# A change to a kernel

A Trainium2 kernel in raw Bass. Each change is traced through the code before it is run; then its result is given, and at the end why.

## The inputs

From the reference program:

~~~python
D_MODEL = 1024
BATCH = 1
SEQ = 128
DEPTH = 2
DEC_BATCH = 1
DEC_SEQ = 512
PAST_LEN = 128
GRID_W = 64
ML_HEADS = 4
ML_HEAD_DIM = 128
ML_WIDTH = ML_HEADS * ML_HEAD_DIM
ML_CHUNK = 64
CV_WIDTH = 512
CV_TAPS = 3
NA_HEADS = 8
NA_HEAD_DIM = 64
NA_WIDTH = NA_HEADS * NA_HEAD_DIM
NA_WIN_ROWS = 8
NA_WIN_COLS = 16
NA_QBLOCK = 16
NA_KBAND = 32
N_BRANCH = 3
N_EXPERTS = 16
EC_CAPACITY_FACTOR = 2
MOE_FF = 1024
ROPE_BASE = 10000.0
NORM_EPS = 1e-6
PROJ_SIZES = (ML_WIDTH, ML_WIDTH, ML_WIDTH, ML_WIDTH, 2 * ML_HEADS, 2 * ML_HEADS,
              CV_WIDTH, CV_WIDTH, CV_WIDTH, NA_WIDTH, NA_WIDTH, NA_WIDTH, N_BRANCH * D_MODEL)
PROJ_WIDTH = sum(PROJ_SIZES)
kernel_name = 'hybrid_mlstm_conv_natten_ec_diffusion_step'
~~~

The reference program's inputs, by name, type and shape:

~~~text
x_prompt: float32 [1, 128, 1024]
x_sample: float32 [1, 512, 1024]
c: float32 [1, 1024]
cache_ctx_k: float32 [1, 2, 128, 8, 64]
cache_ctx_v: float32 [1, 2, 128, 8, 64]
state_mlstm_c: float32 [1, 2, 2, 4, 128, 128]
state_mlstm_n: float32 [1, 2, 2, 4, 128]
state_mlstm_m: float32 [1, 2, 2, 4]
c_ctx: float32 [1024]
ada_w: float32 [2, 1024, 6144]
ada_b: float32 [2, 6144]
norm1_g: float32 [2, 1024]
norm2_g: float32 [2, 1024]
w_in: float32 [2, 1024, 8208]
b_in: float32 [2, 8208]
ml_fbias: float32 [2, 2, 4]
ml_out_g: float32 [2, 512]
cv_w: float32 [2, 3, 512]
na_q_g: float32 [2, 64]
na_k_g: float32 [2, 64]
na_rpb: float32 [2, 8, 15, 31]
w_pa: float32 [2, 512, 1024]
w_pb: float32 [2, 512, 1024]
w_pc: float32 [2, 512, 1024]
w_o: float32 [2, 1024, 1024]
w_router: float32 [2, 1024, 16]
w_gate: float32 [2, 16, 1024, 1024]
w_up: float32 [2, 16, 1024, 1024]
w_down: float32 [2, 16, 1024, 1024]
~~~

## The kernel

This version passes the check below. Parts that the changes do not touch are left out, as marked.

~~~python
import concourse.bass as bass
from concourse import mybir
# ... lines 3 to 8 stand in the diff
P = 128
D = 1024
KD = D // P
DEPTH = 2
TP, TS = 128, 512
T = TP + TS
HALF = T // 2
NTILE = T // P
# ... lines 17 to 20 left out
WB = 512
KB = WB // P
NBLK, QB, KBAND = 4, 16, 32
NE, FF = 16, 1024
CAP_P, CAP_S = 2 * TP // NE, 2 * TS // NE
CAP = CAP_S + CAP_P
NPAIR = NE // 2
# ... lines 28 to 33 left out
C_CB, C_CC, C_CH = 2064, 2576, 3088
C_NQ, C_NK, C_NV, C_GT = 3600, 4112, 4624, 5136
PROJ = C_GT + 3 * D
# ... lines 37 to 39 left out
NPRM = Q_BV + 2 * WB
B_MQ, B_MK, B_MO, B_CB, B_CC, B_CH, B_NQ, B_NK, B_GT = 0, 4, 12, 16, 20, 24, 28, 32, 40
K_ID, K_ONE, K_BLK, K_ROT, K_COS, K_SIN = 0, 128, 256, 384, 512, 1024
# ... lines 43 to 55 stand in the diff
class Signal:
    def __init__(self, sem, per_layer, unit=1):
        self.sem, self.per_layer, self.unit = sem, per_layer, unit
    def at(self, l, k):
        return self.sem, (l * self.per_layer + k) * self.unit
# ... lines 61 to 73 stand in the diff
        par = sb("par", [P, NPRM])
        rowpar = sb("rowpar", [8, 4])
        silu_c = sb("silu_c", [P, KD, 2])
        mod = sb("mod", [P, 48, 2])
        a1 = sb("a1", [P, KD, 2])
        a2 = sb("a2", [P, KD, 2])
        eps = sb("eps", [P, 1])
        acol = sb("acol", [P, 2, NTILE, 8])
        wr = sb("wr", [P, KD, NE])
        wg16 = sb("wg16", [P, KD, 16])
        gq = sb("gq", [P, 1])
        rbias = sb("rbias", [8, 1])
        wend = sb("wend", [P, 8])
# ... lines 87 to 99 stand in the diff
            return a.rearrange("p (%s) -> p %s" % (" ".join(names), " ".join(names)),
                               **{c: s for c, s in zip(names, shape)})
        ident = cst[:, K_ID:K_ID + P]
        ones = cst[:, K_ONE:K_ONE + P]
        blkones = cst[:, K_BLK:K_BLK + P]
        rotate = cst[:, K_ROT:K_ROT + P]
        cosT = cst[:, K_COS:K_COS + TS]
        sinT = cst[:, K_SIN:K_SIN + TS]
# ... lines 108 to 113 stand in the diff
        y_cv = view(Y_TOP - 2 * KB * T, KB, T)
        mq = view(0, HM, T)
        mk = view(2560, HM, T)
        mv = view(5120, NTILE, WB)
# ... lines 118 to 141 left out
        cks = view(NA_C, KB, P)
# ... lines 143 to 145 left out
        assert NA_C + 2560 <= Y_TOP - KB * T
        cc_t = view(5120, KB, T)
        u_pad = view(7680, T + 4)
        conv_t = view(8324, T)
# ... lines 150 to 181 stand in the diff
        x_sq = signal("x_sq", 2 * KD)
        x_ss = signal("x_ss", 2)
        x_root = signal("x_root", 2)
# ... lines 185 to 247 left out
        pick_ready = signal("pick_ready", NPAIR)
        gated_ready = signal("gated_ready", NPAIR)
        scat_ps = signal("scat_ps", NPAIR)
        scat_ready = signal("scat_ready", NPAIR)
        gather_ps = signal("gather_ps", 3 * NPAIR)
        xg_ready = signal("xg_ready", 3 * NPAIR)
        up_ps = signal("up_ps", 2 * NE)
        silu_ready = signal("silu_ready", 2 * NE)
# ... lines 256 to 261 stand in the diff
        pe_passed = semaphore("pe_passed")
        dve_passed = semaphore("dve_passed")
        pool_passed = semaphore("pool_passed")
# ... lines 265 to 278 left out
        U_CV = unit("cv", 3 * KB)
        U_MG = unit("mg", 2 * 3 * KD)
        U_WO = unit("dve", KD)
# ... lines 282 to 290 left out
        def bank(u):
            return 2 * (u % 4)
# ... lines 293 to 301 left out
        SEG = [(0, TP), (TP, T)]
        steps = [(g, hd, d) for g in range(2) for hd in range(HM) for d in range(2)]
        e_before = [0]
        for g, _, _ in steps:
            e_before.append(e_before[-1] + (4 if g else 1))
        def stiles(g, d):
            if g == 0:
                return [(0, 0, P)]
            if d == 0:
# ... lines 311 to 316 stand in the diff
            def load(l, q, src, i=None, j=None):
                s = (q if i is None else j) % NSLOT
                before = l * SLOT_LAYER[s] + slot_uses(q)
                if i is not None:
                    before = before + i * (PAIR_CHUNKS // NSLOT)
                sp.wait_ge(slot_used[s], before + 1)
# ... lines 323 to 350 stand in the diff
            pool.dma_start(cst[:, :], const).then_inc(start_in, 16)
            pool.dma_start(silu_c[:, :, :], cond.rearrange("(k p) c -> p k c", p=P)).then_inc(start_in, 16)
            with pool.Fori(0, DEPTH) as l:
# ... lines 354 to 361 left out
                pool.sem_inc(pool_passed, 1)
                pool.dma_start(new_m[l, 0:HM, :], rowM[0:HM, 0, TP - 1:TP]).then_inc(state_out.sem, 16)
                pool.dma_start(new_m[l, HM:8, :], rowM[HM:8, 1, 0:1]).then_inc(state_out.sem, 16)
                pool.wait_ge(*state_copied.at(l, 8))
                pool.sem_inc(pool_passed, 1)
                pool.dma_start(new_cn[l, :, :, :].rearrange("g d v -> d g v"), cout).then_inc(state_out.sem, 16)
                pool.wait_ge(*h_done.at(l, 16))
                pool.sem_inc(pool_passed, 1)
                pool.dma_start(cks[:, :, :], ckT[l, :, :].rearrange("(j p) t -> p j t", p=P)).then_inc(ctx_in.sem, 16)
                pool.dma_start(cvs, cv[l, :, :]).then_inc(ctx_in.sem, 16)
                for t in range(NTILE):
                    pool.wait_ge(*nv_staged.at(l, t + 1))
                    pool.sem_inc(pool_passed, 1)
                    if t == 0:
                        pool.wait_ge(*head_normed.at(l, 12))
                        pool.sem_inc(pool_passed, 1)
# ... lines 378 to 386 left out
                pool.sem_inc(pool_passed, 1)
# ... lines 388 to 400 left out
                for s in range(8):
# ... lines 402 to 408 left out
                    if 1 <= s <= 6:
                        pool.wait_ge(*score_max.at(l, s + 2))
                        pool.sem_inc(pool_passed, 1)
                        bias_load(s + 1)
                    if s in (3, 5):
                        pool.wait_ge(*att_ps.at(l, (s - 1) // 2 + 1))
                        pool.sem_inc(pool_passed, 1)
# ... lines 416 to 424 left out
        def _(pe):
            def chunk(l, q, n, i=None, j=None):
                s = (q if i is None else j) % NSLOT
                before = l * SLOT_LAYER[s] + slot_uses(q)
                if i is not None:
                    before = before + i * (PAIR_CHUNKS // NSLOT)
                pe.wait_ge(slot_landed[s], (before + 1) * 16)
                return s, ring[:, s, :].rearrange("p (k n) -> p k n", n=n)
# ... lines 433 to 435 left out
            def tile_unit(l, u, weights, acts, nk):
                free_unit(l, u)
                for half in range(2):
                    for k in range(nk):
                        last = pe.matmul(ps[:, bank(u) + half, 0:HALF], weights(k),
# ... lines 441 to 464 stand in the diff
                    pe.wait_ge(*emptied(l, u0 - HM + i))
                    pe.matmul(ps[:, bank(u0 + i), :], rotate, src[:, i, TP:T], start=True, stop=True)\
                        .then_inc(unit_full.sem, 1)
            def head_sums(l, u0, n0, lhs, tmp):
                for i in range(KB):
# ... lines 470 to 483 stand in the diff
                    for half in range(2):
                        last = pe.matmul(ps[:, 2 + half, 0:HALF], ones, h[:, k, half * HALF:(half + 1) * HALF],
                                         start=(k == 0), stop=(k == KD - 1))
                last.then_inc(x_ss.sem, 1)
            def mlstm(l):
                def scores(s):
# ... lines 490 to 493 left out
                    lo, hi = SEG[g]
# ... lines 495 to 498 left out
                def broadcasts(s):
                    g, hd, d = steps[s]
                    lo, hi = SEG[g]
# ... lines 502 to 508 left out
                def sums(s):
                    g, hd, d = steps[s]
                    lo, hi = SEG[g]
# ... lines 512 to 552 left out
            def attention(l):
# ... lines 554 to 572 left out
                def outputs(s):
# ... lines 574 to 576 left out
                    def turn(a):
                        r = 4 * s + a
                        pe.wait_ge(*prob_ready.at(l, r + 1))
                        if r >= 2:
                            pe.wait_ge(*probT_ready.at(l, r - 1))
                        for i in range(nt):
                            last = pe.transpose(ps[:, 4 + r % 2, i * P:(i + 1) * P],
                                                prob[:, s % 2, a, i * P:(i + 1) * P], ident)
                        last.then_inc(probT_ps.sem, 1)
# ... lines 586 to 606 left out
                    for a in range(4):
                        if a < 3:
                            turn(a + 1)
# ... lines 610 to 612 left out
                for s in range(10):
                    if s == 2:
                        pe.wait_ge(*ctx_in.at(l, 2))
                    scores(s)
                    if s:
# ... lines 618 to 631 stand in the diff
                        pe.wait_ge(*yml_ready.at(l, KB))
                    if b == 1:
# ... lines 634 to 655 stand in the diff
                for t in range(NTILE):
                    for k in range(KD):
                        last = pe.matmul(ps[:, 0, t * NE:(t + 1) * NE], h[:, k, t * P:(t + 1) * P], wr[:, k, :],
                                         start=(k == 0), stop=(k == KD - 1))
                last.then_inc(logit_ps.sem, 1)
                for n in range(2 * NTILE):
# ... lines 662 to 673 left out
                pe.sem_inc(pe_passed, 1)
# ... lines 675 to 678 left out
            def experts(l, i):
                n = l * NPAIR + i
                pe.wait_ge(pick_ready.sem, n + 1)
                for dt in range(KD):
                    out = ps[:, dt // 3, (dt % 3) * 2 * CAP:(dt % 3 + 1) * 2 * CAP]\
                        .rearrange("p (e c) -> p e c", e=2)
                    for t in range(1, NTILE):
                        last = pe.matmul(out[:, :, 0:CAP_S], h_tok[:, t, dt * P:(dt + 1) * P],
                                         pick_s[:, t - 1, :, :], start=(t == 1), stop=(t == NTILE - 1))
                    last = pe.matmul(out[:, :, CAP_S:CAP], h_tok[:, 0, dt * P:(dt + 1) * P],
                                     pick_p[:, :, 0:CAP_P], start=True, stop=True)
# ... lines 690 to 692 left out
                for t in range(NTILE - 1):
                    pe.transpose(ps[:, 7, t * P:(t + 1) * P],
# ... lines 695 to 733 stand in the diff
                    q = 7 if dt % 2 == 0 else 5
                    if dt >= 2:
                        pe.wait_ge(x_added.sem, KD * n + dt - 1)
                    pe.matmul(ps[:, b, :], y_s[:, dt * P:(dt + 1) * P], scat_s, start=True, stop=True)
                    pe.matmul(ps[:, q, 0:TP], y_p[0:64, dt * P:(dt + 1) * P], scat_p[0:64, :],
                              start=True, stop=True).then_inc(spread_ps.sem, 1)
# ... lines 740 to 750 stand in the diff
                rope_rows(l, U_RQ, mq, 0)
                project(l, R_MK, U_MK)
                rope_rows(l, U_RK, mk, HM)
                project_tokens(l, R_MV, U_MV)
# ... lines 755 to 765 left out
                pe.sem_inc(pe_passed, 1)
# ... lines 767 to 782 left out
                pe.wait_ge(*emptied(l, U_NV + NTILE - 1))
# ... lines 784 to 794 left out
                pe.sem_inc(pe_passed, 1)
# ... lines 796 to 798 left out
        def _(act):
# ... lines 800 to 831 left out
            def head_roots(l, u0, tmp, scale):
                for i in range(KB):
                    empty(l, u0 + i, tmp[:, i, :], eps[:, :], ACT.Sqrt, scale)
                    act.drain()
                    act.sem_inc(root_ready.sem, 1)
            def mlstm(l):
                for s, (g, hd, d) in enumerate(steps):
# ... lines 839 to 848 left out
                    lo, hi = SEG[g]
# ... lines 850 to 893 left out
            act.wait_ge(start_in, 48)
            act.activation(silu_c[:, :, :], silu_c[:, :, :], ACT.Silu).then_inc(cond_ready, 1)
# ... lines 896 to 901 stand in the diff
                    empty(l, U_MQ + i, mq[:, i, :], bcol(B_MQ + i))
                for i in range(HM):
# ... lines 904 to 919 left out
                for u0, us, b0, dst in ((U_NQ, U_SQ, B_NQ, nq), (U_NK, U_SK, B_NK, nk)):
# ... lines 921 to 926 left out
                    if dst is nk:
                        act.wait_ge(*head_normed.at(l, HM + KB))
# ... lines 929 to 942 left out
                act.activation(aff[:, :, :], aff[:, :, :], ACT.Exp).then_inc(logit_exp.sem, 1)
                for n in range(2 * NTILE):
                    t, half = n // 2, n % 2
                    act.wait_ge(*tok_ps.at(l, n + 1))
                    act.activation(h_tok[:, t, half * 512:(half + 1) * 512], ps[:, 4 + n % 4, :], ACT.Copy)\
                        .then_inc(tok_copied.sem, 1)
                with act.Fori(0, NPAIR) as i:
                    n = l * NPAIR + i
# ... lines 951 to 964 stand in the diff
                                           ps[0:CAP_S, half, :], ACT.Copy)
                            act.activation(y_p[32 * e:32 * e + CAP_P, half * 512:(half + 1) * 512],
                                           ps[CAP_S:CAP, half, :], ACT.Copy).then_inc(down_copied.sem, 1)
                act.wait_ge(*layer_x.at(l, 1))
        @block.vector
        def _(dve):
            def root_x(l, r):
# ... lines 972 to 974 left out
                for k in range(KD):
                    dve.tensor_tensor(h[:, k, :], x[:, k, :], rstd[:, :], ALU.mult).then_inc(x_normed.sem, 1)
            def rope(l, u0, dst):
                for i in range(HM):
                    dve.wait_ge(*unit_full.at(l, u0 + i + 1))
                    dve.tensor_tensor(rope_tmp, ps[:, bank(u0 + i), :], sinT, ALU.mult).then_inc(dve_emptied.sem, 1)
                    dve.tensor_tensor(dst[:, i, TP:T], dst[:, i, TP:T], cosT, ALU.mult)
                    dve.drain()
                    dve.tensor_tensor(dst[:, i, TP:T], dst[:, i, TP:T], rope_tmp, ALU.add).then_inc(roped.sem, 1)
# ... lines 984 to 1015 left out
            def mlstm(l):
                def weights(s):
                    g, hd, d = steps[s]
                    lo, hi = SEG[g]
# ... lines 1020 to 1043 left out
                def divide(s):
                    g, hd, d = steps[s]
                    lo, hi = SEG[g]
# ... lines 1047 to 1056 left out
                    if d == 0:
                        dve.tensor_tensor(y_ml[:, hd, lo:hi], ps[:, 6, 0:n], e, ALU.mult).then_inc(h_done.sem, 1)
# ... lines 1059 to 1087 left out
            def attention(l):
                def maxima(s):
# ... lines 1090 to 1095 left out
                    for a in range(4):
                        dve.wait_ge(*score_ps.at(l, 4 * s + a + 1))
                        dve.sem_inc(dve_passed, 1)
# ... lines 1099 to 1104 left out
                def scale(s):
# ... lines 1106 to 1109 left out
                    for a in range(4):
                        dve.tensor_scalar(prob[:, s % 2, a, 0:w], prob[:, s % 2, a, 0:w], rs[:, s % 2, a:a + 1],
                                          None, ALU.mult).then_inc(prob_ready.sem, 1)
                def copy_out(nb):
                    dve.wait_ge(*att_ps.at(l, nb + 1))
                    src = ps[:, 6 + nb % 2, :].rearrange("p (j q) -> p j q", j=KB)
                    if nb == 0:
                        dve.tensor_copy(y_na[:, :, 0:TP], src).then_inc(att_copied.sem, 1)
# ... lines 1118 to 1130 left out
            def convolution(l):
# ... lines 1132 to 1135 left out
                for i in range(KB):
                    dve.wait_ge(*emptied(l, U_CV + 3 * i))
                    u = U_CV + 3 * i + 1
                    dve.wait_ge(*unit_full.at(l, u + 1))
                    dve.scalar_tensor_tensor(cols(conv_t), pair_ps(u), par[:, Q_BIN + B_CH + i:Q_BIN + B_CH + i + 1],
                                             cols(cc_t[:, i, :]), ALU.add, ALU.mult).then_inc(dve_emptied.sem, 1)
# ... lines 1142 to 1157 left out
                    dve.scalar_tensor_tensor(cols(y_cv[:, i, :]), pair_ps(u),
                                             par[:, Q_BIN + B_CB + i:Q_BIN + B_CB + i + 1], cols(conv_t),
                                             ALU.add, ALU.mult).then_inc(dve_emptied.sem, 1)
                    dve.drain()
                    dve.sem_inc(conv_done.sem, 1)
            def merge(l):
                for i in range(3 * KD):
                    dt = i % KD
                    dve.wait_ge(*emptied(l, U_MG + 2 * i))
                    dve.wait_ge(*unit_full.at(l, U_MG + 2 * i + 2))
# ... lines 1168 to 1174 left out
                    dve.sem_inc(merged_ready.sem, 1)
            def mix_in(l):
# ... lines 1177 to 1187 left out
                dve.sem_inc(x_mixed.sem, KD)
            def route(l):
# ... lines 1190 to 1200 left out
                dve.tensor_tensor(aff[:, :, :], aff[:, :, :], smax[:, :, None].to_broadcast([P, NTILE, NE]),
                                  ALU.mult).then_inc(aff_ready.sem, 1)
# ... lines 1203 to 1222 left out
                dve.tensor_scalar(pos_r[0:NE, :], pos_r[0:NE, :], -1.0, None, ALU.add).then_inc(pos_ready.sem, 1)
# ... lines 1224 to 1228 left out
            def experts(l, i):
# ... lines 1230 to 1234 left out
                pos_p = posT[:, 0, bass.ds(2 * i, 2)][:, :, None].to_broadcast(con)
                aff_p = aff[:, 0, bass.ds(2 * i, 2)][:, :, None].to_broadcast(con)
                dve.tensor_tensor(pick_s[:, :, :, :], iota[:, None, None, :].to_broadcast(lat), pos_s, ALU.is_equal)
                dve.tensor_tensor(pick_p[:, :, :], iota[:, None, 0:32].to_broadcast(con), pos_p, ALU.is_equal)\
                    .then_inc(pick_ready.sem, 1)
                dve.drain()
                dve.tensor_tensor(gated_s[:, :, :, :], pick_s[:, :, :, :], aff_s, ALU.mult)
                dve.tensor_tensor(gated_p[:, :, :], pick_p[:, :, :], aff_p, ALU.mult).then_inc(gated_ready.sem, 1)
# ... lines 1243 to 1256 stand in the diff
                    q = 7 if dt % 2 == 0 else 5
                    dve.scalar_tensor_tensor(x[:, dt, TP:T], ps[:, b, :], mod[:, 40 + dt, 1:2], x[:, dt, TP:T],
                                             ALU.mult, ALU.add)
                    dve.scalar_tensor_tensor(x[:, dt, 0:TP], ps[:, q, 0:TP], mod[:, 40 + dt, 0:1], x[:, dt, 0:TP],
                                             ALU.mult, ALU.add).then_inc(x_added.sem, 1)
# ... lines 1262 to 1264 left out
            with dve.Fori(0, DEPTH) as l:
                dve.wait_ge(*params_in.at(l, 5))
                dve.wait_ge(*mod_ps.at(l, 1))
# ... lines 1268 to 1271 left out
                for a, c, g in ((a1, 8, Q_G1), (a2, 32, Q_G2)):
                    dve.scalar_tensor_tensor(a[:, :, :], mod[:, c:c + 8, :], 1.0,
                                             par[:, g:g + 8][:, :, None].to_broadcast([P, 8, 2]),
                                             ALU.add, ALU.mult).then_inc(scale_ready.sem, 1)
# ... lines 1276 to 1290 left out
                for t in range(NTILE):
# ... lines 1292 to 1296 left out
                    dve.sem_inc(nv_staged.sem, 1)
# ... lines 1298 to 1300 left out
                dve.sem_inc(bias_zeroed.sem, 1)
# ... lines 1302 to 1309 left out
                dve.sem_inc(layer_x.sem, 1)
# ... lines 1311 to 1316 left out
    half = 32
# ... lines 1318 to 1382 left out
        aps.append(nc.dram_tensor(n, v.shape, mybir.dt.from_np(v.dtype), kind="ExternalInput").ap())
# ... lines 1384 to 1396 left out
~~~

## The check

Each version is built for the chip and then run in the instruction-level simulator with its race detector on. The run must end, and the outputs must be finite and agree with the reference within bounds. A version can fail by a data race, a semaphore race, a deadlock, NaN or inf, wrong values, a read of memory that it has not written, or a refusal by the build. The simulator fills memory that was never written with NaN and refuses most reads of bytes that still belong to an earlier tile. The race detector takes semaphore waits and drains, with what follows from them, as order. Queue order serves between TensorE's matmuls and transposes, except in the row-tile case below; on another engine it does not order a compute instruction's write after an earlier compute instruction's read, whatever the distance. It also counts as data races, when nothing orders them, two engines on one PSUM bank and 32-partition quadrant, reads included; two matmuls from different row tiles of one tiling mode into one bank and quadrant; and two Pool instructions in which different Q7 cores both read or both write the same 16 partitions, the cores being counted from each operand's start partition. A wait on an engine's compute instruction covers its earlier compute instructions. Most reads of SBUF or PSUM bytes last written under another tensor's name are refused, padding included.

## Change 1, to the kernel above

~~~diff
--- before.py
+++ after.py
@@ -3,6 +3,7 @@
 from contextlib import ExitStack
 import numpy as np
 F32 = mybir.dt.float32
+F32R = mybir.dt.float32r
 ALU = mybir.AluOpType
 ACT = mybir.ActivationFunctionType
 AX = mybir.AxisListType
@@ -43,13 +44,17 @@
 K_TRI, K_MASK, K_IOTA = 1536, 1792, 1920
 NCONST = 1984
 NSLOT = 4
-ADA_CHUNKS = 6 * D // 512
-(R_MQ, R_MK, R_MV, R_MO, R_NQ, R_NK, R_NV, R_CC, R_CH, R_CB) = range(ADA_CHUNKS, ADA_CHUNKS + 10)
-R_MERGE = R_CB + 1
-R_O = R_MERGE + 9
-R_END = R_O + 2
+CHUNK = 2048
+CC = CHUNK // KD
+ADA_CHUNKS = 6 * D // CC
+(R_MQ, R_MK, R_MV, R_MO, R_NQ, R_NK, R_NV) = range(ADA_CHUNKS, ADA_CHUNKS + 14, 2)
+R_CONV = R_NV + 2
+R_MERGE = R_CONV + 6
+R_O = R_MERGE + 18
+R_END = R_O + 4
 R_EXP = -(-R_END // NSLOT) * NSLOT
-PAIR_CHUNKS = 12
+EXP_CHUNKS = 12
+PAIR_CHUNKS = 2 * EXP_CHUNKS
 def slot_uses(q):
     return sum(1 for c in range(q % NSLOT, q, NSLOT) if c < R_END or c >= R_EXP)
 SLOT_LAYER = [slot_uses(R_EXP + NPAIR * PAIR_CHUNKS + s) for s in range(NSLOT)]
@@ -61,13 +66,15 @@
 def step_program(nc, xT, cond, const, prm, rowp, biasT, ckT, cv, c0, ada_w, w_in, w_pa, w_pb, w_pc,
                  w_o, w_router, w_gate, w_up, w_down, yT, new_k, new_v, new_cn, new_m, nv_dram):
     with ExitStack() as ctx:
-        def sb(name, shape):
-            return ctx.enter_context(nc.sbuf_tensor(name, shape, F32))
+        def sb(name, shape, dtype=F32):
+            return ctx.enter_context(nc.sbuf_tensor(name, shape, dtype))
         def signal(name, per_layer, unit=1):
             return Signal(ctx.enter_context(nc.semaphore(name)), per_layer, unit)
         def semaphore(name):
             return ctx.enter_context(nc.semaphore(name))
-        ring = sb("ring", [P, NSLOT, 4096])
+        ring = sb("ring", [P, NSLOT, CHUNK])
+        w_hi = sb("w_hi", [P, 2, CHUNK], F32R)
+        w_lo = sb("w_lo", [P, 2, CHUNK], F32R)
         x = sb("x", [P, KD, T])
         h = sb("h", [P, KD, T])
         cst = sb("cst", [P, NCONST])
@@ -87,13 +94,21 @@
         mx = sb("mx", [P, 2, 4])
         rs = sb("rs", [P, 2, 4])
         rstd = sb("rstd", [P, T])
-        ARENA = 21760
-        arena = sb("arena", [P, ARENA])
+        ARENA, FF_WORDS = 21760, 13312
+        arena_space = ExitStack()
+        arena = arena_space.enter_context(nc.sbuf_tensor("arena", [P, ARENA], F32))
+        arena_space.close()
+        arena_ff = sb("arena_ff", [P, FF_WORDS])
+        xg_hi = sb("xg_hi", [P, KD, 2, CAP], F32R)
+        xg_lo = sb("xg_lo", [P, KD, 2, CAP], F32R)
+        act_hi = sb("act_hi", [P, 2, KD, CAP], F32R)
+        act_lo = sb("act_lo", [P, 2, KD, CAP], F32R)
+        ctx.enter_context(nc.sbuf_tensor("arena_rest", [P, ARENA - FF_WORDS - 4 * 2 * KD * CAP], F32))
         ps = ctx.enter_context(nc.psum_tensor("ps", [P, 8, 512], F32))
-        def view(at, *shape):
+        def view(at, *shape, store=arena, size=ARENA):
             n = int(np.prod(shape))
-            assert at + n <= ARENA
-            a = arena[:, at:at + n]
+            assert at + n <= size
+            a = store[:, at:at + n]
             if len(shape) == 1:
                 return a
             names = "abcd"[:len(shape)]
@@ -108,6 +123,7 @@
         iota = cst[:, K_IOTA:K_IOTA + CAP_S]
         def tri(d):
             return cst[:, K_TRI + d * P:K_TRI + (d + 1) * P]
+        mod_row = view(0, 2, 512)[0:2, :, :]
         Y_TOP = ARENA - KB * T
         y_ml = view(Y_TOP, KB, T)
         y_na = view(Y_TOP - KB * T, KB, T)
@@ -150,32 +166,35 @@
         merged = view(0, KD, T)
         gate_t = view(9728, 2, T)
         prod_t = view(11008, T)
-        h_tok = view(0, NTILE, D)
-        aff = view(5120, NTILE, NE)
-        posT = view(5200, NTILE, NE)
-        smax = view(5280, NTILE)
-        affT = view(5312, T)
-        work = view(5952, T)
-        mask_r = view(6592, T)
-        pos_r = view(7232, T)
-        top8 = view(7872, 8)
-        pick_s = view(7936, NTILE - 1, 2, CAP_S)
-        pick_p = view(8448, 2, 32)
-        gated_s = view(8512, NTILE - 1, 2, CAP_S)
-        gated_p = view(9024, 2, 32)
-        scat_s = view(9088, TS)
-        scat_p = view(9600, TP)
-        xg = view(9728, KD, 2, CAP)
-        act_t = view(11008, 2, KD, CAP)
-        silu_t = view(12288, 2, 4, CAP)
-        y_s = view(12928, D)
-        y_p = view(13952, D)
+        def ff(at, *shape):
+            return view(at, *shape, store=arena_ff, size=FF_WORDS)
+        h_tok = ff(0, NTILE, D)
+        aff = ff(5120, NTILE, NE)
+        posT = ff(5200, NTILE, NE)
+        smax = ff(5280, NTILE)
+        affT = ff(5312, T)
+        work = ff(5952, T)
+        mask_r = ff(6592, T)
+        pos_r = ff(7232, T)
+        top8 = ff(7872, 8)
+        pick_s = ff(7936, NTILE - 1, 2, CAP_S)
+        pick_p = ff(8448, 2, 32)
+        gated_s = ff(8512, NTILE - 1, 2, CAP_S)
+        gated_p = ff(9024, 2, 32)
+        scat_s = ff(9088, TS)
+        scat_p = ff(9600, TP)
+        silu_t = ff(9728, 512)
+        y_s = ff(10240, D)
+        y_p = ff(11264, D)
+        act_row = ff(12288, 2, 512)
         slot_landed = [semaphore(f"slot{s}_landed") for s in range(NSLOT)]
         slot_used = [semaphore(f"slot{s}_used") for s in range(NSLOT)]
         start_in = semaphore("start_in")
         cond_ready = semaphore("cond_ready")
         consts_set = semaphore("consts_set")
         params_in = signal("params_in", 5, 16)
+        mod_row_ps = signal("mod_row_ps", ADA_CHUNKS // 2)
+        mod_row_copied = signal("mod_row_copied", ADA_CHUNKS // 2)
         mod_ps = signal("mod_ps", 1)
         mod_ready = signal("mod_ready", 1)
         scale_ready = signal("scale_ready", 2)
@@ -256,6 +275,12 @@
         act_ready = signal("act_ready", 2 * NE)
         down_ps = signal("down_ps", 2 * NE)
         down_copied = signal("down_copied", 2 * NE)
+        actT_ps = signal("actT_ps", 2 * NE)
+        actT_hi = signal("actT_hi", 2 * NE)
+        actT_ready = signal("actT_ready", 2 * NE)
+        xg_hi_ready = signal("xg_hi_ready", 3 * NPAIR)
+        hi_ready = semaphore("hi_ready")
+        half_used = [semaphore(f"split{b}_used") for b in range(2)]
         spread_ps = signal("spread_ps", KD * NPAIR)
         x_added = signal("x_added", KD * NPAIR)
         stored = semaphore("stored")
@@ -311,6 +336,8 @@
                 return [(i, i * P, TS) for i in range(4)]
             return [(i, 0, (i + 1) * P) for i in (3, 2, 1, 0)]
         asteps = [(None, 0), (None, 1)] + [(n, g) for n in range(NBLK) for g in range(2)]
+        expert_chunks = [(w, kh, nh) for nh in range(2) for w in (w_gate, w_up) for kh in range(2)] + \
+                        [(w_down, kh, nh) for kh in range(2) for nh in range(2)]
         block = ctx.enter_context(nc.Block())
         @block.sync
         def _(sp):
@@ -323,28 +350,34 @@
                 n = src.shape[2]
                 dst = ring[:, s, :].rearrange("p (k n) -> p k n", n=n)
                 sp.dma_start(dst, src).then_inc(slot_landed[s], 16)
-            def rows_of(w, c, n=512):
+            def rows_of(w, c, n=CC):
                 return w.rearrange("(k p) n -> p k n", p=P)[:, :, c:c + n]
             with sp.Fori(0, DEPTH) as l:
                 ada_l = ada_w[l, :, :]
                 win_l = w_in[l, :, :]
                 for q in range(ADA_CHUNKS):
-                    load(l, q, rows_of(ada_l, 512 * q))
+                    load(l, q, rows_of(ada_l, CC * q))
                 for q, c in ((R_MQ, C_MQ), (R_MK, C_MK), (R_MV, C_MV), (R_MO, C_MO), (R_NQ, C_NQ),
-                             (R_NK, C_NK), (R_NV, C_NV), (R_CC, C_CC), (R_CH, C_CH), (R_CB, C_CB)):
-                    load(l, q, rows_of(win_l, c))
+                             (R_NK, C_NK), (R_NV, C_NV)):
+                    for j in range(2):
+                        load(l, q + j, rows_of(win_l, c + CC * j))
+                for j in range(2):
+                    for b, c in enumerate((C_CC, C_CH, C_CB)):
+                        load(l, R_CONV + 3 * j + b, rows_of(win_l, c + CC * j))
                 for b, w in enumerate((w_pa, w_pb, w_pc)):
-                    load(l, R_MERGE + 3 * b, rows_of(w[l, :, :], 0, D))
                     for j in range(2):
-                        load(l, R_MERGE + 3 * b + 1 + j, rows_of(win_l, C_GT + b * D + 512 * j))
-                for j in range(2):
-                    load(l, R_O + j, rows_of(w_o[l, :, :], 512 * j))
+                        load(l, R_MERGE + 6 * b + 3 * j, rows_of(w[l, :, :], 512 * j, 512))
+                        for g in range(2):
+                            load(l, R_MERGE + 6 * b + 3 * j + 1 + g,
+                                 rows_of(win_l, C_GT + b * D + CC * (2 * j + g)))
+                for j in range(4):
+                    load(l, R_O + j, rows_of(w_o[l, :, :], CC * j))
                 with sp.Fori(0, NPAIR) as i:
                     for e in range(2):
-                        for j, (w, half) in enumerate(((w_gate, 0), (w_up, 0), (w_gate, 1), (w_up, 1),
-                                                       (w_down, 0), (w_down, 1))):
-                            load(l, R_EXP + 6 * e + j, rows_of(w[l, 2 * i + e, :, :], 512 * half),
-                                 i, 6 * e + j)
+                        for j, (w, kh, nh) in enumerate(expert_chunks):
+                            load(l, R_EXP + EXP_CHUNKS * e + j,
+                                 rows_of(w[l, 2 * i + e, 512 * kh:512 * (kh + 1), :], 512 * nh, 512),
+                                 i, EXP_CHUNKS * e + j)
         @block.gpsimd
         def _(pool):
             pool.dma_start(x[:, :, :], xT.rearrange("(k p) t -> p k t", p=P)).then_inc(start_in, 16)
@@ -441,24 +474,27 @@
                                          acts(k)[:, half * HALF:(half + 1) * HALF],
                                          start=(k == 0), stop=(k == nk - 1))
                 return last.then_inc(unit_full.sem, 1)
-            def project(l, q, u0, stride=1):
-                s, w = chunk(l, q, 512)
-                for f in range(4):
-                    last = tile_unit(l, u0 + stride * f, lambda k: w[:, k, f * P:(f + 1) * P],
-                                     lambda k: h[:, k, :], KD)
-                release(s)
+            def project(l, q, u0):
+                for j in range(2):
+                    s, w = chunk(l, q + j, CC)
+                    for f in range(2):
+                        last = tile_unit(l, u0 + 2 * j + f, lambda k: w[:, k, f * P:(f + 1) * P],
+                                         lambda k: h[:, k, :], KD)
+                    release(s)
             def release(s):
                 pe.drain()
                 pe.sem_inc(slot_used[s], 1)
             def project_tokens(l, q, u0):
-                s, w = chunk(l, q, 512)
+                two = [chunk(l, q + j, CC) for j in range(2)]
                 for t in range(NTILE):
                     free_unit(l, u0 + t)
-                    for k in range(KD):
-                        last = pe.matmul(ps[:, bank(u0 + t), :], h[:, k, t * P:(t + 1) * P], w[:, k, :],
-                                         start=(k == 0), stop=(k == KD - 1))
+                    for j, (s, w) in enumerate(two):
+                        for k in range(KD):
+                            last = pe.matmul(ps[:, bank(u0 + t), j * CC:(j + 1) * CC], h[:, k, t * P:(t + 1) * P],
+                                             w[:, k, :], start=(k == 0), stop=(k == KD - 1))
                     last.then_inc(unit_full.sem, 1)
-                release(s)
+                for s, _ in two:
+                    release(s)
             def rope_rows(l, u0, src, first):
                 for i in range(HM):
                     free_unit(l, u0 + i)
@@ -470,14 +506,28 @@
                     pe.wait_ge(*sq_ready.at(l, n0 + i + 1))
                     tile_unit(l, u0 + i, lambda k: lhs, lambda k: tmp[:, i, :], 1)
             def modulation(l):
+                def turn(r):
+                    pe.wait_ge(*mod_row_copied.at(l, r + 1))
+                    pe.sem_inc(pe_passed, 1)
+                    for f in range(4):
+                        last = pe.transpose(ps[:, 0, 2 * (4 * r + f):2 * (4 * r + f) + 2],
+                                            mod_row[:, r % 2, f * P:(f + 1) * P], ident[0:2, 0:2])
+                    return last
                 for q in range(ADA_CHUNKS):
-                    s, w = chunk(l, q, 512)
-                    for f in range(4):
-                        for k in range(KD):
-                            last = pe.matmul(ps[:, 0, 2 * (4 * q + f):2 * (4 * q + f) + 2],
-                                             w[:, k, f * P:(f + 1) * P], silu_c[:, k, :],
-                                             start=(k == 0), stop=(k == KD - 1))
+                    s, w = chunk(l, q, CC)
+                    r = q // 2
+                    if q % 2 == 0 and r >= 2:
+                        pe.wait_ge(*mod_row_copied.at(l, r - 1))
+                    for k in range(KD):
+                        last = pe.matmul(ps[0:2, 4 + r % 2, (q % 2) * CC:(q % 2 + 1) * CC], silu_c[:, k, :],
+                                         w[:, k, :], start=(k == 0), stop=(k == KD - 1))
                     last.then_inc(slot_used[s], 1)
+                    if q % 2:
+                        pe.drain()
+                        pe.sem_inc(mod_row_ps.sem, 1)
+                        if r:
+                            turn(r - 1)
+                turn(ADA_CHUNKS // 2 - 1).then_inc(mod_ps.sem, 1)
             def x_sums(l, r):
                 for k in range(KD):
                     pe.wait_ge(*x_sq.at(l, r * KD + k + 1))
@@ -618,14 +668,15 @@
                         outputs(s - 1)
                 outputs(9)
             def convolution(l):
-                slots = [chunk(l, q, 512) for q in (R_CC, R_CH, R_CB)]
-                for f in range(KB):
-                    for j, (s, w) in enumerate(slots):
-                        tile_unit(l, U_CV + 3 * f + j, lambda k: w[:, k, f * P:(f + 1) * P],
-                                  lambda k: h[:, k, :], KD)
-                pe.drain()
-                for s, _ in slots:
-                    pe.sem_inc(slot_used[s], 1)
+                for j in range(2):
+                    slots = [chunk(l, R_CONV + 3 * j + b, CC) for b in range(3)]
+                    for f in range(2):
+                        for b, (s, w) in enumerate(slots):
+                            tile_unit(l, U_CV + 3 * (2 * j + f) + b, lambda k: w[:, k, f * P:(f + 1) * P],
+                                      lambda k: h[:, k, :], KD)
+                    pe.drain()
+                    for s, _ in slots:
+                        pe.sem_inc(slot_used[s], 1)
             def merge(l):
                 for b, y in enumerate((y_ml, y_cv, y_na)):
                     if b == 0:
@@ -634,22 +685,24 @@
                         pe.wait_ge(*conv_done.at(l, KB))
                     if b == 2:
                         pe.wait_ge(*att_copied.at(l, 5))
-                    sp_, wp = chunk(l, R_MERGE + 3 * b, D)
                     for j in range(2):
-                        sg, wgt = chunk(l, R_MERGE + 3 * b + 1 + j, 512)
-                        for f in range(4):
-                            dt = 4 * j + f
-                            u = U_MG + 2 * (b * KD + dt)
-                            tile_unit(l, u, lambda k: wgt[:, k, f * P:(f + 1) * P], lambda k: h[:, k, :], KD)
-                            tile_unit(l, u + 1, lambda k: wp[:, k, dt * P:(dt + 1) * P], lambda k: y[:, k, :], KB)
-                        release(sg)
-                    release(sp_)
+                        sp, wp = chunk(l, R_MERGE + 6 * b + 3 * j, 512)
+                        for g in range(2):
+                            sg, wgt = chunk(l, R_MERGE + 6 * b + 3 * j + 1 + g, CC)
+                            for f in range(2):
+                                dt = 4 * j + 2 * g + f
+                                u = U_MG + 2 * (b * KD + dt)
+                                tile_unit(l, u, lambda k: wgt[:, k, f * P:(f + 1) * P], lambda k: h[:, k, :], KD)
+                                tile_unit(l, u + 1, lambda k: wp[:, k, dt % 4 * P:(dt % 4 + 1) * P],
+                                          lambda k: y[:, k, :], KB)
+                            release(sg)
+                        release(sp)
             def mix_out(l):
                 pe.wait_ge(*merged_ready.at(l, 24))
-                for j in range(2):
-                    s, w = chunk(l, R_O + j, 512)
-                    for f in range(4):
-                        tile_unit(l, U_WO + 4 * j + f, lambda k: w[:, k, f * P:(f + 1) * P],
+                for j in range(4):
+                    s, w = chunk(l, R_O + j, CC)
+                    for f in range(2):
+                        tile_unit(l, U_WO + 2 * j + f, lambda k: w[:, k, f * P:(f + 1) * P],
                                   lambda k: merged[:, k, :], KD)
                     release(s)
             def route(l):
@@ -695,39 +748,51 @@
                                  gated_s[:, t, :, :].rearrange("p e c -> p (e c)"), ident)
                 pe.transpose(ps[0:64, 3, 0:TP], gated_p[:, :, :].rearrange("p e c -> p (e c)"), ident)\
                     .then_inc(scat_ps.sem, 1)
+                pe.wait_ge(xg_ready.sem, 3 * n + 3)
+                pe.wait_ge(scat_ready.sem, n + 1)
                 for e in range(2):
                     m = n * 2 + e
-                    for half in range(2):
-                        c = 6 * e + 2 * half
-                        sg, wg = chunk(l, R_EXP + c, 512, i, c)
-                        su, wu = chunk(l, R_EXP + c + 1, 512, i, c + 1)
-                        if half == 0 and e == 0:
-                            pe.wait_ge(xg_ready.sem, 3 * n + 3)
-                            pe.wait_ge(scat_ready.sem, n + 1)
-                        if half == 0 and e == 1:
-                            pe.wait_ge(act_ready.sem, 2 * m - 1)
-                        if half == 1 and e == 1:
-                            pe.wait_ge(act_ready.sem, 2 * m)
-                        for b, w, s in ((3 + 2 * half, wg, sg), (4 + 2 * half, wu, su)):
-                            for f in range(4):
-                                for k in range(KD):
-                                    last = pe.matmul(ps[:, b, f * CAP:(f + 1) * CAP], w[:, k, f * P:(f + 1) * P],
-                                                     xg[:, k, e, :], start=(k == 0), stop=(k == KD - 1))
-                            last.then_inc(slot_used[s], 1)
-                        pe.drain()
-                        pe.sem_inc(up_ps.sem, 1)
-                    for half in range(2):
-                        c = 6 * e + 4 + half
-                        s, w = chunk(l, R_EXP + c, 512, i, c)
-                        pe.wait_ge(act_ready.sem, 2 * m + 1 + 1)
-                        if e == 1:
-                            pe.wait_ge(down_copied.sem, 2 * m - 1 + half)
-                        for f in range(KD):
-                            last = pe.matmul(ps[0:CAP, half, :], act_t[:, e, f, :], w[:, f, :],
-                                             start=(f == 0), stop=(f == KD - 1))
-                        last.then_inc(slot_used[s], 1)
-                        pe.drain()
-                        pe.sem_inc(down_ps.sem, 1)
+                    def turn_act(half):
+                        pe.wait_ge(act_ready.sem, 2 * m + half + 1)
+                        for f in range(4):
+                            last = pe.transpose(ps[:, 7, f * CAP:(f + 1) * CAP],
+                                                act_row[0:CAP, half, f * P:(f + 1) * P], ident[0:CAP, 0:CAP])
+                        last.then_inc(actT_ps.sem, 1)
+                    for c, (w, kh, nh) in enumerate(expert_chunks):
+                        q = EXP_CHUNKS * e + c
+                        s = q % NSLOT
+                        pe.wait_ge(slot_used[s], l * SLOT_LAYER[s] + slot_uses(R_EXP + q) + 1
+                                   + i * (PAIR_CHUNKS // NSLOT) + 1)
+                        hi = w_hi[:, q % 2, :].rearrange("p (k n) -> p k n", k=4)
+                        lo = w_lo[:, q % 2, :].rearrange("p (k n) -> p k n", k=4)
+                        if c == 8:
+                            pe.wait_ge(actT_ready.sem, 2 * m + 1)
+                        if c == 10:
+                            pe.wait_ge(actT_ready.sem, 2 * m + 2)
+                        if e == 1 and c in (8, 9):
+                            pe.wait_ge(down_copied.sem, 2 * m - 1 + nh)
+                        if c < 8:
+                            b = 3 + 2 * nh + (w is w_up)
+                            a_hi, a_lo = xg_hi[:, :, e, :], xg_lo[:, :, e, :]
+                        else:
+                            b = nh
+                            a_hi, a_lo = act_hi[:, e, :, :], act_lo[:, e, :, :]
+                        for k in range(4):
+                            kk = 4 * kh + k
+                            for part, (a, ww) in enumerate(((a_hi, hi), (a_hi, lo), (a_lo, hi))):
+                                last = pe.matmul(ps[0:CAP, b, :], a[:, kk, :], ww[:, k, :],
+                                                 start=(kk == 0 and part == 0), stop=(kk == KD - 1 and part == 2))
+                        last.then_inc(half_used[q % 2], 1)
+                        if c in (3, 7):
+                            pe.drain()
+                            pe.sem_inc(up_ps.sem, 1)
+                        if c in (10, 11):
+                            pe.drain()
+                            pe.sem_inc(down_ps.sem, 1)
+                        if c == 5:
+                            turn_act(0)
+                        if c == 8:
+                            turn_act(1)
                 pe.wait_ge(down_copied.sem, 4 * n + 4)
                 for dt in range(KD):
                     b = 2 if dt % 2 == 0 else 6
@@ -740,11 +805,11 @@
                 pe.wait_ge(x_added.sem, KD * n + KD)
             for s in range(NSLOT):
                 pe.sem_inc(slot_used[s], 1)
+            for b in range(2):
+                pe.sem_inc(half_used[b], 1)
             pe.wait_ge(cond_ready, 1)
             with pe.Fori(0, DEPTH) as l:
                 modulation(l)
-                pe.drain()
-                pe.sem_inc(mod_ps.sem, 1)
                 x_sums(l, 0)
                 pe.wait_ge(*h_ready.at(l, KD))
                 project(l, R_MQ, U_MQ)
@@ -896,6 +961,10 @@
             act.wait_ge(consts_set, 1)
             with act.Fori(0, DEPTH) as l:
                 act.wait_ge(*params_in.at(l, 5))
+                for r in range(ADA_CHUNKS // 2):
+                    act.wait_ge(*mod_row_ps.at(l, r + 1))
+                    act.activation(mod_row[:, r % 2, :], ps[0:2, 4 + r % 2, :], ACT.Copy)\
+                        .then_inc(mod_row_copied.sem, 1)
                 square_x(l, 0)
                 norm_x(l, 0)
                 for i in range(HM):
@@ -951,14 +1020,27 @@
                     for j in range(3):
                         act.wait_ge(gather_ps.sem, 3 * n + j + 1)
                         w = 3 if j < 2 else 2
-                        act.activation(xg[:, 3 * j:3 * j + w, :, :].rearrange("p a e c -> p (a e c)"),
-                                       ps[:, j, 0:w * 2 * CAP], ACT.Copy).then_inc(xg_ready.sem, 1)
+                        act.activation(xg_hi[:, 3 * j:3 * j + w, :, :].rearrange("p a e c -> p (a e c)"),
+                                       ps[:, j, 0:w * 2 * CAP], ACT.Copy).then_inc(xg_hi_ready.sem, 1)
                     for e in range(2):
                         m = 2 * n + e
-                        for half in range(2):
-                            act.wait_ge(up_ps.sem, 2 * m + half + 1)
-                            act.activation(silu_t[:, half, :, :].rearrange("p f c -> p (f c)"),
-                                           ps[:, 3 + 2 * half, 0:4 * CAP], ACT.Silu).then_inc(silu_ready.sem, 1)
+                        for c in range(EXP_CHUNKS):
+                            q = EXP_CHUNKS * e + c
+                            s = q % NSLOT
+                            act.wait_ge(slot_landed[s], (l * SLOT_LAYER[s] + slot_uses(R_EXP + q)
+                                                         + i * (PAIR_CHUNKS // NSLOT) + 1) * 16)
+                            act.wait_ge(half_used[q % 2], n * (PAIR_CHUNKS // 2) + q // 2 + 1)
+                            act.activation(w_hi[:, q % 2, :], ring[:, s, :], ACT.Copy).then_inc(hi_ready, 1)
+                            if c in (5, 9):
+                                half = (c - 5) // 4
+                                act.wait_ge(up_ps.sem, 2 * m + half + 1)
+                                act.activation(silu_t[0:CAP, :], ps[0:CAP, 3 + 2 * half, :], ACT.Silu)\
+                                    .then_inc(silu_ready.sem, 1)
+                            if c in (7, 10):
+                                half = (c - 7) // 3
+                                act.wait_ge(actT_ps.sem, 2 * m + half + 1)
+                                act.activation(act_hi[:, e, 4 * half:4 * half + 4, :].rearrange("p f c -> p (f c)"),
+                                               ps[:, 7, 0:4 * CAP], ACT.Copy).then_inc(actT_hi.sem, 1)
                         for half in range(2):
                             act.wait_ge(down_ps.sem, 2 * m + half + 1)
                             act.activation(y_s[64 * e:64 * e + CAP_S, half * 512:(half + 1) * 512],
@@ -1243,14 +1325,34 @@
                 dve.wait_ge(scat_ps.sem, n + 1)
                 dve.tensor_copy(scat_s, ps[:, 7, :])
                 dve.tensor_copy(scat_p[0:64, :], ps[0:64, 3, 0:TP]).then_inc(scat_ready.sem, 1)
+                for j in range(3):
+                    w = 3 if j < 2 else 2
+                    at = slice(3 * j, 3 * j + w)
+                    dve.wait_ge(xg_hi_ready.sem, 3 * n + j + 1)
+                    dve.tensor_tensor(xg_lo[:, at, :, :].rearrange("p a e c -> p (a e c)"),
+                                      ps[:, j, 0:w * 2 * CAP],
+                                      xg_hi[:, at, :, :].rearrange("p a e c -> p (a e c)").bitcast(F32),
+                                      ALU.subtract).then_inc(xg_ready.sem, 1)
                 for e in range(2):
                     m = 2 * n + e
-                    for half in range(2):
-                        dve.wait_ge(silu_ready.sem, 2 * m + half + 1)
-                        dve.tensor_tensor(act_t[:, e, 4 * half:4 * half + 4, :].rearrange("p f c -> p (f c)"),
-                                          ps[:, 4 + 2 * half, 0:4 * CAP],
-                                          silu_t[:, half, :, :].rearrange("p f c -> p (f c)"), ALU.mult)\
-                            .then_inc(act_ready.sem, 1)
+                    for c in range(EXP_CHUNKS):
+                        q = EXP_CHUNKS * e + c
+                        dve.wait_ge(hi_ready, n * PAIR_CHUNKS + q + 1)
+                        dve.tensor_tensor(w_lo[:, q % 2, :], ring[:, q % NSLOT, :], w_hi[:, q % 2, :].bitcast(F32),
+                                          ALU.subtract).then_inc(slot_used[q % NSLOT], 1)
+                        if c in (5, 9):
+                            half = (c - 5) // 4
+                            dve.wait_ge(silu_ready.sem, 2 * m + half + 1)
+                            dve.tensor_tensor(act_row[0:CAP, half, :], ps[0:CAP, 4 + 2 * half, :], silu_t[0:CAP, :],
+                                              ALU.mult).then_inc(act_ready.sem, 1)
+                        if c in (7, 10):
+                            half = (c - 7) // 3
+                            dve.wait_ge(actT_hi.sem, 2 * m + half + 1)
+                            at = slice(4 * half, 4 * half + 4)
+                            dve.tensor_tensor(act_lo[:, e, at, :].rearrange("p f c -> p (f c)"),
+                                              ps[:, 7, 0:4 * CAP],
+                                              act_hi[:, e, at, :].rearrange("p f c -> p (f c)").bitcast(F32),
+                                              ALU.subtract).then_inc(actT_ready.sem, 1)
                 for dt in range(KD):
                     dve.wait_ge(spread_ps.sem, KD * n + dt + 1)
                     b = 2 if dt % 2 == 0 else 6
~~~

### Trace

1. Inventory, in diff order.
 - F32R is added. The chunk becomes 2048 words; R_* and PAIR_CHUNKS = 24 are renumbered.
 - `ring` shrinks; `w_hi`, `w_lo` are new. `arena` is released and overlaid by `arena_ff`, `xg_hi/lo`, `act_hi/lo`, `arena_rest`; `view` takes a store.
 - `mod_row` is new in arena; the FF views move to `arena_ff`.
 - New semaphores: mod_row_ps, mod_row_copied, actT_ps, actT_hi, actT_ready, xg_hi_ready, hi_ready, half_used.
 - `expert_chunks` is added; SP loads are reordered in narrower chunks.
 - PE: `project`, `project_tokens`, `modulation` (banks 0, 4, 5), `convolution`, `merge`, `mix_out`, `experts` (banks 0, 1, 3 to 7), initial half_used increments.
 - ACT: modulation row copies, hi copies, silu, act_hi. DVE: xg_lo, w_lo, act_row, act_lo.

2. Space. The old ring is 4*4096 = 16384 words. The new one is 8192 + 4096 + 4096 = 16384. The overlay is 13312 + 4*1280 + 3328 = 21760 with CAP = 80, equal to ARENA. Growth is zero.

3. Ring numbering. ADA_CHUNKS = 24, R_MQ = 24, R_NV = 36, R_CONV = 38, R_MERGE = 44, R_O = 62, R_END = 66, R_EXP = 68. 68 is a multiple of 4, so `j % NSLOT` and `q % NSLOT` agree. Chunks 66 and 67 are skipped by `slot_uses` on every engine. A pair uses each slot 24/4 = 6 times, as `i * (PAIR_CHUNKS // NSLOT)` says. SP's load order matches use: conv takes 38..40 and then 41..43; merge takes the projection chunk followed by two gate chunks. At most three slots are held, so SP always advances.

4. Chunk shapes. A 256-column chunk views as k = 8. A projection chunk of 512 rows by 512 columns has k = 4; `dt % 4 * P` selects inside it. Expert chunks are 512 rows by 512 columns, again 2048 words. U_CV + 3*(2j+f)+b covers the same twelve units; U_WO + 2j+f covers eight.

5. `project_tokens` puts two groups in one bank. Does the second start destroy the first? The PSUM page of the Trainium skill says `first_mm` clears bits, not data, and the first group has ended by then.

6. Modulation. Row r goes to `ps[0:2, 4 + r % 2]`. At r = 2 PE waits mod_row_copied 1, so row 0 has been copied. At r = 11 it waits for 10, so row 9 has been copied. ACT overwrites `mod_row[:, r % 2]` after mod_row_ps r+1. That increment follows a drain, which follows `turn(r - 2)`, so the old read is finished. The last turn waits for 12 copies and carries mod_ps. Columns 2*(4r+f) run 0..95, the former layout. The transpose is [2,128] to [128,2] with `ident[0:2, 0:2]`, fp32 throughout.

7. Does `mod_row` collide in arena words 0..1023? In layer 1 these held `h_tok`. ACT ended the previous layer with `act.wait_ge(*layer_x.at(l, 1))`, after the experts, and rewrites the words under the arena name before PE reads them. `mq` is written there after unit_full, behind all PE turns. Banks 4 and 5 were last read before the final x_added, for which PE waits.

8. Expert chunk pipeline. PE starts half_used at 1. For q = 0 and 1 ACT needs 1; for q = 2 it needs 2, meaning chunk 0 has been used; for q = 23 it needs 12; for n = 1, q = 0 it needs 13, and twelve uses plus one give 13. DVE waits hi_ready n*24+q+1. PE waits slot_used before+2, the value after DVE's increment. PE's read of `w_hi` is ordered through DVE's wait on hi_ready. Overwriting `w_lo` is ordered through half_used, hi_ready and DVE.

9. slot_used now has PE and DVE increments: a semaphore race? DVE's increment for a slot comes after its chunk landed, and SP issued that load only after `sp.wait_ge(slot_used[s], before + 1)` had seen PE's last one. The next layer's PE increments likewise follow a landing. SP overwrites a slot after DVE's read, and ACT's read preceded that by hi_ready.

10. Could the act turns deadlock? At c = 5 ACT copies (needs chunk 3 used), then waits up_ps 2m+1, given after c = 3. DVE increments slot_used for chunk 5 before waiting for silu, so PE passes c = 5 and `turn_act(0)` gets act_ready. ACT at c = 7 needs chunk 5 used and then actT_ps. PE's c = 7 needs DVE's w_lo of chunk 7, which precedes DVE's actT_hi wait; up_ps 2m+2 follows. At c = 9 ACT needs chunk 7 used and up_ps 2m+2. PE runs c = 8 after actT_ready 2m+1, then `turn_act(1)` waits for DVE's c = 9 product. At c = 10 ACT needs chunk 8 used and actT_ps 2m+2; PE then gets actT_ready 2m+2. Chunk 11 needs chunk 9. No cycle appears.

11. Banks. Gate and up use 3, 4 for nh = 0 and 5, 6 for nh = 1. Bank 3 held scat_p, released by scat_ready. The next expert reuses 3, 4 after act_ready 2m+1, and 5, 6 after 2m+2. Bank 7 is rewritten by turn_act(1) behind actT_ready 2m+1, and by the next turn_act(0) or spread behind 2m+2. Down uses 0 and 1: xg_ready 3n+3 covers both readers of the gather banks, and for e = 1 `down_copied.sem, 2 * m - 1 + nh` is exactly the same half of the previous expert. DVE reads gather bank j after ACT's xg_hi_ready for j.

12. Small buffers. Is the single `silu_t` overwritten early? ACT's c = 9 write waits for chunk 7's use, which PE issues after turn_act(0) had act_ready 2m+1. The next expert's write follows actT_ps 2m+2. `act_row` is rewritten behind up_ps, after PE's transposes.

13. Arithmetic. K order: kh = 0 starts at kk = 0 and part 0, kh = 1 stops at kk = 7. Outputs are token rows [80, 512], then transposed into feature tiles 4*half..+3, matching the down kk. hi*hi + hi*lo + lo*hi leaves only lo*lo out. Both operands of each matmul are F32R and are written as F32R by ACT or DVE. Each DVE subtract has at most one PSUM input; the SBUF pairs start at partition 0.

14. Bytes under the new names. `silu_t`, `act_row` are read in rows 0:80, which are written; `y_s` gets all 128 rows; xg and act are written whole. `y_p[0:64]` is read although ACT writes rows 0..15 and 32..47 only. The filling of rows 16..31 and 48..63 is not printed. If nothing writes them, the read meets bytes of arena's `prod_t`. The old position overlapped `y_cv`, so a zero fill, if any, must be per layer and would follow the view's new name. This stays open.

15. Weighing. Every printed count and ordering closes. The riskiest new access is ACT's overwrite of `w_hi[:, q % 2, :]`, closed by `act.wait_ge(half_used[q % 2], n * (PAIR_CHUNKS // 2) + q // 2 + 1)`. Residual risk is a stale-name read in unprinted parts (`y_p` rows) or a build rule on F32R. The forecast is a pass.

Verdict before the run: it passes the check (chance of passing: 75 in 100).

### Result

The version passed the check.

## Why change 1 passed

A near version deadlocked:

~~~text
DeadlockException: Deadlock detected!
simulate(): machine quiescent with 6 timeline(s) still parked — deadlock:
  Core 0: SP waits for PE, PE waits for SP.
  The program has branches, so an instruction said to be still to come may never run.
  Core 0: SP is stuck at I-13332 (FusedRegOps, just before kernel.py:352): slot0_used (Sem104) is 12 and must be >= 13. PE I-1799 (Matmult, kernel.py:521) adds 1 on each pass of its loop, and PE is stuck in that loop at I-13914; 22 more instructions would add to it.
[cut]
~~~

From that version to this one:

~~~diff
--- before.py
+++ after.py
@@ -367,7 +367,8 @@
                 for b, w in enumerate((w_pa, w_pb, w_pc)):
                     for j in range(2):
-                        load(l, R_MERGE + 6 * b + j, rows_of(w[l, :, :], 512 * j, 512))
-                    for j in range(4):
-                        load(l, R_MERGE + 6 * b + 2 + j, rows_of(win_l, C_GT + b * D + CC * j))
+                        load(l, R_MERGE + 6 * b + 3 * j, rows_of(w[l, :, :], 512 * j, 512))
+                        for g in range(2):
+                            load(l, R_MERGE + 6 * b + 3 * j + 1 + g,
+                                 rows_of(win_l, C_GT + b * D + CC * (2 * j + g)))
                 for j in range(4):
                     load(l, R_O + j, rows_of(w_o[l, :, :], CC * j))
@@ -685,16 +686,16 @@
                     if b == 2:
                         pe.wait_ge(*att_copied.at(l, 5))
-                    wp = [chunk(l, R_MERGE + 6 * b + j, 512) for j in range(2)]
-                    for j in range(4):
-                        sg, wgt = chunk(l, R_MERGE + 6 * b + 2 + j, CC)
-                        for f in range(2):
-                            dt = 2 * j + f
-                            u = U_MG + 2 * (b * KD + dt)
-                            tile_unit(l, u, lambda k: wgt[:, k, f * P:(f + 1) * P], lambda k: h[:, k, :], KD)
-                            tile_unit(l, u + 1, lambda k: wp[dt // 4][1][:, k, dt % 4 * P:(dt % 4 + 1) * P],
-                                      lambda k: y[:, k, :], KB)
-                        release(sg)
-                    for s, _ in wp:
-                        release(s)
+                    for j in range(2):
+                        sp, wp = chunk(l, R_MERGE + 6 * b + 3 * j, 512)
+                        for g in range(2):
+                            sg, wgt = chunk(l, R_MERGE + 6 * b + 3 * j + 1 + g, CC)
+                            for f in range(2):
+                                dt = 4 * j + 2 * g + f
+                                u = U_MG + 2 * (b * KD + dt)
+                                tile_unit(l, u, lambda k: wgt[:, k, f * P:(f + 1) * P], lambda k: h[:, k, :], KD)
+                                tile_unit(l, u + 1, lambda k: wp[:, k, dt % 4 * P:(dt % 4 + 1) * P],
+                                          lambda k: y[:, k, :], KB)
+                            release(sg)
+                        release(sp)
             def mix_out(l):
                 pe.wait_ge(*merged_ready.at(l, 24))
~~~

Four ring slots serve chunks in order, so SP's load of chunk q+4 waits until chunk q is released. Code fixes this: `sp.wait_ge(slot_used[s], before + 1)`. The easiest place to break it is merge, where a projection chunk stays held while gate chunks pass.

Here R_MERGE = 44. Chunk 44 (slot 0) is held over gates 45 and 46, then freed by `release(sp)`. Chunk 47 is the next projection, and gate 48, again slot 0, can load. PE holds at most two chunks, and the held one is freed two chunks later.

The near version took `wp = [chunk(l, R_MERGE + 6 * b + j, 512) for j in range(2)]`, chunks 44 and 45, and freed both only after all four gates. The gates were 46 to 49, so 48 needed the slot that 44 still held. `slot_uses(48)` is 12, so SP needed 13. The initial increment plus eleven releases (chunks 0, 4 up to 40) give 12, just as the message prints: "slot0_used (Sem104) is 12 and must be >= 13". It names SP and PE as waiting on each other. The message does not name the chunk, but only chunk 48 in layer 0 makes SP wait for 13 on slot 0. Order and release point changed together on SP and PE. Chip behaviour: not run.

The trace in hindsight. The forecast was right. Step 3 reached the deciding place and gave the true order, "merge takes the projection chunk followed by two gate chunks", but closed it falsely: "At most three slots are held, so SP always advances". The near version also held at most three (44, 45 and one gate) and stopped. What matters is that chunk q is released before PE needs chunk q+4; in the passing version 44 is freed after 46, ahead of 48. Step 10's expert interleaving recounts correctly. Step 14 left the unwritten `y_p` rows open because their fill is left out; the pass settles that for the simulator, as it does step 15's doubt about a build rule on F32R.

To carry over. When ring chunks are split or reordered, check for each long-held chunk q that the consumer releases it before it needs chunk q plus the slot count. Counting how many slots are held at once does not show this.
